# A change to a kernel

A Trainium2 kernel in Tile. Each change is traced through the code before it is run; then its result is given, and at the end why.

## The inputs

From the reference program:

~~~python
D_MODEL = 1024
BATCH = 1
SEQ = 512
DEPTH = 2
N_MIXERS = 2
N_CONV = (DEPTH + 1) // 2
N_ATTN = DEPTH // 2
CONV_WIDTH = 31
N_HEADS = 8
HEAD_DIM = D_MODEL // (2 * N_HEADS)
V_DIM = 2 * HEAD_DIM
Q_BLOCK = 128
NUM_BUCKETS = 32
MAX_EXACT = NUM_BUCKETS // 2
MAX_DISTANCE = 128
D_FF = int(math.ceil(8 * D_MODEL / 3 / 256) * 256)
PLE_DIM = 256
EPS = 1e-6
kernel_name = "hybrid_conformer_diffattn_trunk"
_drawn_inputs = setup_inputs
def setup_inputs(seed: int = 0) -> dict:
    key = jax.random.key(seed)
    ks = iter(jax.random.split(key, 64))
    f32 = jnp.float32
    def nrm(shape, scale):
        return jax.random.normal(next(ks), shape, f32) * scale
    def gain(shape):
        return 1.0 + nrm(shape, 0.05)
    D = D_MODEL
    return {
        "x": nrm((BATCH, SEQ, D), 1.0),
        "p": nrm((DEPTH, BATCH, SEQ, PLE_DIM), 1.0),
        "conv_norm_g": gain((N_CONV, D)),
        "conv_w_pw1": nrm((N_CONV, D, 2 * D), D ** -0.5),
        "conv_b_pw1": nrm((N_CONV, 2 * D), 0.02),
        "conv_dw_w": nrm((N_CONV, CONV_WIDTH, D), CONV_WIDTH ** -0.5),
        "conv_dw_b": nrm((N_CONV, D), 0.02),
        "conv_ln_g": gain((N_CONV, D)),
        "conv_ln_b": nrm((N_CONV, D), 0.02),
        "conv_w_pw2": nrm((N_CONV, D, D), D ** -0.5),
        "conv_b_pw2": nrm((N_CONV, D), 0.02),
        "attn_norm_g": gain((N_ATTN, D)),
        "attn_w_qkv": nrm((N_ATTN, D, 3 * D), D ** -0.5),
        "attn_q_norm_g": gain((N_ATTN, HEAD_DIM)),
        "attn_k_norm_g": gain((N_ATTN, HEAD_DIM)),
        "attn_lambda_q1": nrm((N_ATTN, HEAD_DIM), 0.1),
        "attn_lambda_k1": nrm((N_ATTN, HEAD_DIM), 0.1),
        "attn_lambda_q2": nrm((N_ATTN, HEAD_DIM), 0.1),
        "attn_lambda_k2": nrm((N_ATTN, HEAD_DIM), 0.1),
        "attn_sub_norm_g": gain((N_ATTN, V_DIM)),
        "attn_w_o": nrm((N_ATTN, D, D), D ** -0.5),
        "rel_bias": nrm((NUM_BUCKETS, N_HEADS), 0.5),
        "ffn_norm_g": gain((DEPTH, D)),
        "ffn_w_gate": nrm((DEPTH, D, D_FF), D ** -0.5),
        "ffn_w_up": nrm((DEPTH, D, D_FF), D ** -0.5),
        "ffn_w_down": nrm((DEPTH, D_FF, D), D_FF ** -0.5),
        "ple_norm_g": gain((DEPTH, D)),
        "ple_w_gate": nrm((DEPTH, D, D), D ** -0.5),
        "ple_w_proj": nrm((DEPTH, PLE_DIM, D), PLE_DIM ** -0.5),
    }
def setup_inputs(seed=0):
    import zlib
    import numpy as np
    out = dict(_drawn_inputs(seed))
    spreads = {}
    factors = {'conv_b_pw1': 3.077,
     'conv_ln_b': 3.371,
     'attn_q_norm_g': 3.123,
     'attn_k_norm_g': 3.233,
     'attn_lambda_k1': 2.939,
     'attn_lambda_k2': 4.573,
     'attn_sub_norm_g': 2.749,
     'ple_norm_g': 5.69}
    for name, (base, spread) in spreads.items():
        noise = np.random.default_rng([zlib.crc32(name.encode()), seed]).standard_normal(out[name].shape)
        drawn = base * np.exp(spread * noise) if base else spread * noise
        out[name] = __import__('jax').numpy.asarray(drawn.astype(out[name].dtype))
    for name, factor in factors.items():
        out[name] = (out[name] * factor).astype(out[name].dtype)
    return out
~~~

## The kernel

This version passes the check below. Parts that the changes do not touch are left out, as marked.

~~~python
import math
from functools import partial
from contextlib import ExitStack, nullcontext
import numpy as np
import concourse.bass as bass
import concourse.tile as tile
from concourse import mybir
from concourse._compat import with_exitstack
from concourse.masks import make_identity
F32 = mybir.dt.float32
F32R = mybir.dt.float32r
AF = mybir.ActivationFunctionType
ALU = mybir.AluOpType
AX = mybir.AxisListType
PSUM = bass.MemoryType.PSUM
DRAM = bass.MemoryType.DRAM
P = 128
S = 512
D = 1024
NC = D // P
NH = 8
DH = 64
KW = 31
DFF = 2816
FC = DFF // P
PARTS = [(0, 6), (6, 8), (14, 8)]
EPS = 1e-6
LAMBDA_INIT = 0.8 - 0.6 * math.exp(-0.3 * 1)
NEG = -1.0e30
RW = 640
VEC = {}
_at = 0
for _n, _c in (
    ("conv_g", 8), ("b_pw1", 16), ("dw_b", 8), ("ln_g", 8), ("ln_b", 8), ("b_pw2", 8),
    ("attn_g", 8), ("ffn_g0", 8), ("ffn_g1", 8), ("ple_g0", 8), ("ple_g1", 8),
    ("sub_g", 1), ("q_g", 1), ("k_g", 1),
):
    VEC[_n] = (_at, _c)
    _at += _c
NV = _at
SHIFT = 1
WARM = 9
ALONE = (7,)
CUTS = 2
LO_ON_POOL = (2, 4, 6)
PE_TAPS = (0, 0, 0, 0, 0, 0, 0, 4)
POOL_TAPS = (10, 0, 11, 0, 11, 0, 0, 7)
PHASED = (1, 3, 5, 6)
BETWEEN = ((), (0,), (), (1, 2), (), (3, 4), (), (5,))
BEHIND = ((), (), (), (), (), (), (), (6,))
NPH = 4
FG = P // NPH
LAGS = (KW + NPH - 2) // NPH + 1
LEAD = LAGS - 1
TAPS = []
for _c in range(NC):
    if _c in PHASED:
        TAPS += [(_c, g, m) for g in range(NPH) for m in (0, 4)] + [(_c, None, LAGS - 1)]
    else:
        TAPS += [(_c, j) for j in range(0, PE_TAPS[_c], 4)]
KDUP = "G"
HALVES = slice(0, DH), slice(DH, P)
LT = 2
LA = 4
PACK = True
OPS_AT = (1, 2, 4, 5)
HOOKS = {5: (None,), 6: (1, 3), 7: (0, 2, 4, 5)}
HT = S // 2
PACE1 = ("","s","ss","","","","","","","S","S","Ss","","Sss","sSss","sss","s")
GLO = 1
QKV = (("q", 0, (0, 0, 0, 0)), ("v", 0, (1, 1, 1, 2)), ("q", 1, (1, 1, 1, 2)), ("q", 2, (1, 1, 2, 1)), ("v", 1, (1, 1, 2, 2)), ("q", 3, (1, 1, 1, 1)))
PROJ1 = 16 + 2 + 8 + 2 * FC + 3 * NC + 8 + 4 * len(QKV)
@with_exitstack
def trunk(ctx, tc, xT, xtok, pT, wts, diag, dww, vec, rel, onehot, lamv, out):
    nc = tc.nc
    V, A, G, T = nc.vector, nc.scalar, nc.gpsimd, nc.tensor
    pool = ctx.enter_context(tc.tile_pool(name="sb", bufs=1))
    psum = ctx.enter_context(tc.tile_pool(name="ps", bufs=1, space=PSUM))
    dram = ctx.enter_context(tc.tile_pool(name="dr", bufs=1, space=DRAM))
    uid = [0]
    def sb(shape, tag, bufs, dt=F32):
        uid[0] += 1
        return pool.tile(shape, dt, tag=tag, name=f"{tag}_{uid[0]}", bufs=bufs)
    def ps(tag, bufs, shape=(P, S)):
        uid[0] += 1
        return psum.tile(list(shape), F32, tag=tag, name=f"{tag}_{uid[0]}", bufs=bufs)
    mm = lambda: ps("mm", 4)
    sc = lambda: ps("sc", 2)
    tp = lambda: ps("tp", 2)
    wk = lambda dt=F32, shape=(P, S): sb(list(shape), "wk", 4, dt)
    big = lambda dt=F32, shape=(P, S): sb(list(shape), "big", 5, dt)
    f = lambda ap: ap.bitcast(F32)
    vt = sb([P, 480], "vec", 1)[:, :NV]
    nc.scalar.dma_start(vt, vec)
    def col(name, i=0):
        a, _ = VEC[name]
        return vt[:, a + i : a + i + 1]
# ... lines 98 to 104 left out
    V.memset(meps, DH * EPS)
    t = wk()[:, 0:P]
    h = [sb([P, S], f"h{c}", 1) for c in range(NC)]
    V.memset(t, 1.0)
    V.tensor_copy(ones_r, t)
    t = tp()
    for k in range(WARM):
        T.matmul(t[:, 0:P], ident, ones, start=True, stop=True)
    wnext = [0]
    loaded = [None]
    def weight(n=1024, pieces=1, between=(), eng=V, after=(None, None), home=None, parts=None, bufs=1):
        i = wnext[0]
        wnext[0] += 1
        raw = sb([P, 1024], *(home or ("wraw", 2)))
        hi = sb([P, 1024], *((parts[0], bufs) if parts else ("whi", 4)), F32R)
        lo = sb([P, 1024], *((parts[1], bufs) if parts else ("wlo", 4)), F32R)
        for k in range(pieces):
            cut = slice(k * n // pieces, (k + 1) * n // pieces)
            loaded[0] = nc.sync.dma_start(raw[:, cut], wts[i, :, cut])
            if k < len(between):
                between[k]()
            with tc.issue_after(after[1].ins) if after[1] else nullcontext():
                A.copy(hi[:, cut], raw[:, cut])
            with tc.issue_after(after[0].ins) if after[0] else nullcontext():
                eng.tensor_tensor(lo[:, cut], raw[:, cut], f(hi[:, cut]), ALU.subtract)
        return hi, lo
    def mm3(acc, a, b, first, last, **kw):
        (ah, al), (bh, bl) = a, b
        T.matmul(acc, al, bh, start=first, stop=False, **kw)
        T.matmul(acc, ah, bh, start=False, stop=False, **kw)
        return T.matmul(acc, ah, bl, start=False, stop=last, **kw)
    def weight_in_h(i, c):
        raw = sb([P, 1024], "wraw", 2)
        nc.sync.dma_start(raw, wts[i])
        parts = [], []
        for k in range(2):
            cut = slice(k * S, (k + 1) * S)
            hi, lo = (sb([P, S], f"h{c + 2 * j + k}", 1, F32R) for j in range(2))
            A.copy(hi, raw[:, cut])
            V.tensor_tensor(lo, raw[:, cut], f(hi), ALU.subtract)
            parts[0].append(hi)
            parts[1].append(lo)
        return parts
    def wpart(w, k):
        return tuple(
            t[k // 4][:, (k % 4) * P : (k % 4 + 1) * P] if isinstance(t, list) else t[:, k * P : (k + 1) * P] for t in w
        )
    def both(t):
        return t[:, 0], t[:, 1]
    def row_sums(t):
        s = sb([P, P // 2], "r8", 2)[:, :4]
        V.tensor_reduce(out=s, in_=t.rearrange("p (b k) -> p b k", b=4), op=ALU.add, axis=AX.X)
        return s
    def split_scaled(src, scale, hi, lo):
        A.activation(hi, src, AF.Copy, scale=scale)
        V.scalar_tensor_tensor(lo, src, scale, f(hi), ALU.mult, ALU.subtract)
    class Norm:
        def __init__(self, g, acc_engine=None):
            self.g, self.u = g, []
            self.pool_lo = self.last_hi = None
            self.eng = acc_engine or G
        def split(self, c, home=None):
            hi, lo = home or both(sb([P, 2, S], f"A{c}", 1, F32R))
            split_scaled(h[c], col(self.g, c), hi, lo)
            self.u.append((hi, lo))
        def chunk(self, c):
            self.split(c)
            if c == 0:
                self.acc = sb([P, S], "acc", 1)
                A.activation(self.acc, h[c], AF.Square)
            else:
                sq = wk()
                self.square = A.activation(sq, h[c], AF.Square)
                self.last = self.eng.tensor_tensor(self.acc, self.acc, sq, ALU.add)
        def factors_of(self, sums):
            self.dg = diagonal(rsqrt_cols(sums, 4, 1.0 / D))
        def columns(self):
            t = tp()
            for b in range(4):
                cut = slice(b * P, (b + 1) * P)
                T.transpose(t[:, cut], self.acc[:, cut], ident)
            return rsqrt_cols(row_sums(t), 4, 1.0 / D)
        def diagonal(self):
            r = self.columns()
            rh = sb([P, P // 2], "r8", 2, F32R)[:, :4]
            rl = sb([P, P // 2], "v8", 2)[:, :4]
            V.tensor_copy(rh, r)
            V.tensor_tensor(rl, r, f(rh), ALU.subtract)
            self.dg = diagonal(f(rh), F32R), diagonal(rl, F32R)
        def rows(self):
            r = sb([P, S], "rb", 1)
            self.spread = spread(self.dg)
            last_rows[0] = A.copy(r, self.spread)
            return r
# ... lines 199 to 216 left out
    last_pow = [None]
    def rsqrt_cols(src, n, inv):
        v = sb([P, P // 2], "v8", 2)[:, :8]
        last_v[0] = V.tensor_scalar(v[:, :n], src, inv, EPS, ALU.mult, ALU.add)
        r = sb([P, P // 2], "r8", 2)[:, :8]
        last_pow[0] = G.tensor_tensor(r[:, :n], v[:, :n], mhalf[:, :n], ALU.pow)
        return r[:, :n]
    def diagonal(r, dt=F32):
        dg = wk(dt)
        V.tensor_tensor(
            dg.rearrange("p (b t) -> p b t", b=4),
            ident.unsqueeze(1).to_broadcast([P, 4, P]),
            r.unsqueeze(2).to_broadcast([P, 4, P]),
            ALU.mult,
        )
        return dg
    last_spread, last_rows = [None], [None]
    def spread(dg):
        t = tp()
        if not isinstance(dg, tuple):
            last_spread[0] = T.matmul(t, ones, dg, start=True, stop=True)
            return t
        for i, d in enumerate(dg):
            T.matmul(t, ones_r, d, start=i == 0, stop=i == 1)
        return t
    norm = Norm("conv_g")
    wnext[0] = 4
    def early_home(c):
        if c < 2:
            return both(sb([P, 2, S], f"B{c}", 1, F32R))
        if c < 5:
            return tuple(sb([P, S], f"D{2 * (c - 2) + i}", 1, F32R) for i in range(2))
        tags = ("wth", "wtl") if c < 7 else ("C1", "C1")
        return tuple(sb([P, S], t, 2, F32R) for t in tags)
    raws = [sb([P, 1024], "wraw", 2) for _ in range(2)] + [sb([P, 1024], f"B{i}", 1) for i in (2, 3)]
    first = [tuple(sb([P, 1024], t, 4, F32R) for t in ("whi", "wlo")) for _ in range(4)]
    pieces = slice(0, HT), slice(HT, S), slice(S, 1024)
    whole = slice(0, 1024)
    def load(c):
        nc.sync.dma_start(h[c], xT[c])
    def fetch(i, cut, eng=nc.sync):
        return eng.dma_start(raws[i][:, cut], wts[i, :, cut])
    fetch(1, pieces[0], nc.scalar)
    tokens_in = [sb([P, 2, S], f"B{4 + b}", 1) for b in range(4)]
    def load_tokens(b):
        nc.sync.dma_start(tokens_in[b], xtok[b].rearrange("p (j k) -> p j k", j=2))
# ... lines 263 to 280 left out
        dwt = sb([P, NC * KW], "C4", 2)
# ... lines 282 to 284 left out
    def square(b):
        t = tokens_in[b]
        A.activation(t, t, AF.Square, accum_out=sums_x[:, b : b + 1])
    def first_split(i, cut):
        hi, lo = first[i]
        A.copy(hi[:, cut], raws[i][:, cut])
        V.tensor_tensor(lo[:, cut], raws[i][:, cut], f(hi[:, cut]), ALU.subtract)
    with tc.manual_schedule(engines={V.engine, A.engine}):
# ... lines 293 to 310 left out
        norm.factors_of(sums_x)
    def pfeatures(layer, parts):
        for k, (hi, lo) in enumerate(parts):
            raw = sb([P, 1024], "wraw", 2)[:, :S]
            nc.sync.dma_start(raw, pT[layer, :, k * S : (k + 1) * S])
            A.copy(hi, raw)
            with tc.issue_after(last_part[0].ins) if layer == 0 else nullcontext():
                (G if layer == 0 else V).tensor_tensor(lo, raw, f(hi), ALU.subtract)
        return parts
    last_product = [None]
    def project(ph, m, w, o, step=lambda: None, gate=nullcontext):
        acc = mm()
        for k in range(2):
            with gate():
                last_product[0] = mm3(acc, wpart(w, 2 * (m % 4) + k), ph[k], k == 0, k == 1)
            step()
        last_copy[0] = A.copy(o, acc)
        return o
    last_copy = [None]
    y = [None] * NC
    PAD = KW - 1
# ... lines 332 to 340 left out
    def half(w):
        acc = mm()
        for k in range(NC):
            mm3(acc, wpart(w, k), norm.u[k], k == 0, k == NC - 1)
        return acc
    def wt(c, j):
        return dwt[:, c * KW + j : c * KW + j + 1]
    def after_weights(c):
        return tc.issue_after(pair_loads[c].ins)
    def pe_taps(c):
        acc = accs[c] = sc() if c < NC - 2 else mm()
# ... lines 352 to 362 left out
    def phased_in(c, src):
        d = dram.tile([P, S], F32, tag=f"pi{c}", name=f"pi{c}")
        nc.sync.dma_start(d, src)
        xs = ups[c] = sb([P, NPH, LEAD + P], "C1", 2)
        G.memset(xs[:, :, :LEAD], 0.0)
        for i in range(NPH):
            nc.sync.dma_start(
                xs[i * FG : (i + 1) * FG, :, LEAD:],
                bass.AP(d.tensor, d.offset + i * P, [[S, FG], [FG * S, NPH], [1, P]]),
            )
# ... lines 373 to 389 left out
                both_ = sb([P, 2, 4, P], "C5", 2)
# ... lines 391 to 399 left out
    def phased_taps(c, acc):
        with after_weights(c):
            mats, last = phased_mats(c)
        for g in range(NPH):
            for m in range(LAGS):
                w = last[:, g] if m == LAGS - 1 else mats[g][m // 4][:, m % 4]
                last_tap[0] = T.matmul(
                    acc[:, g * P : (g + 1) * P], w, ups[c][:, g, LEAD - m : LEAD - m + P],
                    start=(m == 0), stop=(m == LAGS - 1),
                )
    def phased_out(c):
        o = big()
        A.copy(o, accs[c])
        d = dram.tile([P, S], F32, tag=f"po{c}", name=f"po{c}")
# ... lines 414 to 421 left out
        def shift():
            V.scalar_tensor_tensor(
                both_[:, 0].rearrange(tok, r=NPH), both_[:, 1].rearrange("p (r n) -> p n r", r=NPH), col("dw_b", c),
                shrow.rearrange(tok, r=NPH), ALU.add, ALU.add,
            )
            y[c] = both_[:, 0]
# ... lines 428 to 436 left out
        up, acc = ups[c], accs[c]
# ... lines 438 to 455 left out
        def taps(js):
            for j in js:
                last = V.scalar_tensor_tensor(sum_, tap(j), wt(c, j), sum_, ALU.mult, ALU.add)
            return last
# ... lines 460 to 490 left out
    macc = sb([P, S], "acc", 1)
# ... lines 492 to 502 left out
        sq = sums["sq"] = wk()
        at = last_factor[0] if c > NC - 3 else outs[c + 1] if c > 3 else None
# ... lines 505 to 508 left out
        def add_square():
            last_sq[0] = G.tensor_tensor(sums["acc"], sums["acc"], sq, ALU.add)
# ... lines 511 to 519 left out
            def late_rest(acc, w, k):
                (ah, al), (bh, bl) = wpart(w, k), norm.u[k]
                T.matmul(acc, ah, bh, start=k == 0, stop=False)
                T.matmul(acc, ah, bl, start=False, stop=False)
                return T.matmul(acc, al, bh, start=False, stop=k == NC - 1)
# ... lines 525 to 539 left out
            ph = pfeatures(0, [(sb([P, S], t, 2, F32R), sb([P, S], t, 2, F32R)) for t in ("wth", "wtl")])
# ... lines 541 to 580 left out
            up = ups[c] = sb([P, S + PAD], "C0", 2)
# ... lines 582 to 590 left out
    pp = []
    pw = [weight(), weight(eng=G, after=(formed, None))]
    def factor(after, acc=None):
# ... lines 594 to 597 left out
            pw.append(sb([P, 2, S], "C4", 2))
# ... lines 599 to 613 left out
    sums["mean"] = tp()
    def turned_blocks(t, src):
        for b in range(4):
            cut = slice(b * P, (b + 1) * P)
            r = T.transpose(t[:, cut], src[:, cut], ident)
        return r
    parts = {}
    with tc.issue_after(last_product[0].ins):
        for n, t, src in (("m0", sc(), macc), ("s0", mm(), sums["acc"]), ("m1", sc(), y[NC - 1]), ("s1", mm(), sums["sq"])):
# ... lines 623 to 632 left out
    def reduced(i, n):
        out = col_sums[:, 4 * i : 4 * i + 4]
        V.tensor_reduce(out=out, in_=parts[n].rearrange("p (b k) -> p b k", b=4), op=ALU.add, axis=AX.X)
        return out
# ... lines 637 to 644 left out
    outer.append(weight(eng=G, after=(last_pow[0], None), home=("C5", 2), parts=("C2", "C3"), bufs=2))
    dg, drow, lrow = wk(), wk(), tp()
    def centre(c):
        V.scalar_tensor_tensor(y[c], sums["mean"], -1.0 / D, y[c], ALU.mult, ALU.add)
    def scaled_by_row(c):
        V.tensor_tensor(y[c], y[c], lrow, ALU.mult)
    def silu(out, c):
        return A.activation(out, y[c], AF.Silu, scale=col("ln_g", c), bias=col("ln_b", c))
    z = []
    def rest(c):
        return V.tensor_tensor(z[c][1], y[c], f(z[c][0]), ALU.subtract)
    with tc.manual_schedule(engines={V.engine, A.engine}):
# ... lines 657 to 677 left out
        for c in range(3, NC + 1):
# ... lines 679 to 686 left out
            if c == 3:
                third = lo, hi
    def linear(n_in, src, consume, group0=1, before=None, after=None, split={}, home=None, given={}, at={}):
        m = 0
        while m < NC:
# ... lines 692 to 718 left out
    norm = Norm("ffn_g0")
    def add_conv(m, acc):
        V.scalar_tensor_tensor(h[m], acc, col("b_pw2", m), h[m], ALU.add, ALU.add)
        norm.chunk(m)
    linear(NC, z, add_conv, 3, split={3: third, 4: (lo, None)}, given=dict(enumerate(outer)))
    def tops(tag):
        return lambda k: [sb([P, 4, HT], tag(k) if isinstance(tag(k), str) else tag(k)[j], 2, F32R) for j in range(2)]
    def lowers(j):
        tags = ("wth", "wtl") if j == 0 else ("bias", "bias")
        return [sb([P, 2, HT], t, 2, F32R) for t in tags]
    class Operands:
        def __init__(self, norm, spare):
            self.norm = norm
            self.tops, self.uppers, lowers = spare()
            self.low = []
            for j in range(2):
                lh, ll = lowers(j)
                self.low += [(lh[:, i], ll[:, i]) for i in range(2)]
            self.at = {n: [None] * 4 for n in ("B11", "B21", "B22", "T1", "T2", "T3", "T4")}
        def chunk(self, k, rb):
            ub = sb([P, 2, S], "B6", 1)
            u1, u2 = both(ub)
            for c, u in ((k, u1), (k + 4, u2)):
                V.scalar_tensor_tensor(u, h[c], col(self.norm.g, c), rb, ALU.mult, ALU.mult)
            (u11, u12), (u21, u22) = ((u[:, :HT], u[:, HT:]) for u in (u1, u2))
            hi1, lo1 = self.low[k]
            A.copy(hi1, u11)
            hi2, lo2 = self.uppers(k)
            A.copy(hi2, u2)
            t = sb([P, 4, HT], "B7", 1)
            V.tensor_tensor(t[:, 0], u12, u11, ALU.subtract)
            V.tensor_tensor(t[:, 1], u22, t[:, 0], ALU.subtract)
            V.tensor_tensor(t[:, 2], u22, u12, ALU.subtract)
            V.tensor_tensor(t[:, 3], u21, t[:, 1], ALU.subtract)
            hi, lo = self.tops(k)
            A.copy(hi, t)
            V.tensor_tensor(lo1, u11, f(hi1), ALU.subtract)
            self.at["B11"][k] = hi1, lo1
            V.tensor_tensor(lo2, u2, f(hi2), ALU.subtract)
            self.at["B21"][k] = hi2[:, :HT], lo2[:, :HT]
            self.at["B22"][k] = hi2[:, HT:], lo2[:, HT:]
            V.tensor_tensor(lo, t, f(hi), ALU.subtract)
            for i in range(4):
                self.at[f"T{i + 1}"][k] = hi[:, i], lo[:, i]
    class Unit:
        def __init__(self, n, first, raws):
            self.n, self.first = n, first
            self.raws = raws
            self.i = wnext[0]
            wnext[0] += 2
            self.w = {}
        def load(self):
            self.raw = []
            for j in range(2):
                raw = sb([P, 2, S], *(("wraw", 2) if self.raws == "wraw" else (f"A{j}", 1)))
                nc.sync.dma_start(raw, wts[self.i + j].rearrange("p (j k) -> p j k", j=2))
                self.raw.append(raw)
            self.sums = sb([P, 2, S], f"A{2 + self.n % 2}", 1)
            self.s3 = sb([P, 2, S], f"A{6 + self.n % 2}", 1)[:, 0]
        def two(self, src, a, b):
            hi, lo = sb([P, 2, S], "whi", 4, F32R), sb([P, 2, S], "wlo", 4, F32R)
            A.copy(hi, src)
            V.tensor_tensor(lo, src, f(hi), ALU.subtract)
            for j, n in enumerate((a, b)):
                self.w[n] = hi[:, j], lo[:, j]
        def prep(self, step):
            (r0, r1), s, s3 = self.raw, self.sums, self.s3
            if step == 0:
# ... lines 787 to 807 left out
            else:
                self.two(r1, "S4", "A22")
        def product(self, acc, w, b, first):
            for k in range(4):
                cut = slice(k * P, (k + 1) * P)
                mm3(acc, tuple(t[:, cut] for t in self.w[w]), self.b[b][k], first and k == 0, k == 3,
                    skip_group_check=True)
# ... lines 815 to 842 left out
        def start(self):
            self.out = big(), big()
        def ready(self, j, k):
            cut = slice(k * HT, (k + 1) * HT)
            src = self.a[:, :HT] if (j, k) == (1, 0) else self.out[j][:, cut]
            A.activation(self.out[j][:, cut], src, AF.Silu)
    class Up(Unit):
        def start(self):
            self.out = wk(), wk()
            self.done = [0, 0]
# ... lines 853 to 866 left out
    def ffn(norm, after, spare):
        rb = None
        ops = Operands(norm, spare)
        def units(n, hid):
            us = []
            for i in range(0, n, 2):
                g, u = Gate(2 * (i // 2), i == 0, "A"), Up(2 * (i // 2) + 1, False, "wraw")
                g.hid = hid
                u.gate, u.at, u.hid = g, i, hid
                us += [g, u]
            for x in us:
                x.b = ops.at
            return us
# ... lines 880 to 909 left out
        for at, (f0, n) in enumerate(PARTS):
# ... lines 911 to 937 left out
            def add(m, acc):
                V.tensor_tensor(h[m], acc, h[m], ALU.add)
                if at == len(PARTS) - 1:
                    after.chunk(m)
            hooks = {}
            if at < len(PARTS) - 1:
                n2 = PARTS[at + 1][1]
                now = wnext[0]
                wnext[0] += NC
                us = units(n2, [None] * n2)
                end = wnext[0]
                wnext[0] = now
                x = us[0]
                for m, steps in HOOKS.items():
                    hooks[m] = partial(lambda steps: [x.load() if k is None else x.prep(k) for k in steps], steps)
            linear(n, hid, add, 2, at=hooks)
            if hooks:
                wnext[0] = end
    def ple(norm, pp, after, last_cuts=1):
        def sums(m, cuts=1):
            w = weight()
            for i in range(cuts):
                cut = slice(i * S // cuts, (i + 1) * S // cuts)
                acc = mm()[:, cut]
                for k in range(NC):
                    mm3(acc, wpart(w, k), tuple(t[:, cut] for t in norm.u[k]), k == 0, k == NC - 1)
                yield m, acc, cut
        def gate(m, acc, cut):
            t = big()[:, cut]
            V.tensor_tensor(t, acc, rb[:, cut], ALU.mult)
            A.activation(t, t, AF.Sigmoid)
            V.tensor_tensor(t, t, pp[m][:, cut], ALU.mult)
            V.tensor_tensor(h[m][:, cut], h[m][:, cut], t, ALU.add)
            after(m, cut)
        first = list(sums(0))
        norm.diagonal()
        second = list(sums(1))
        rb = norm.rows()
        for part in first + second:
            gate(*part)
        for m in range(2, NC):
            for part in sums(m, last_cuts if m == NC - 1 else 1):
                gate(*part)
    def spare0():
        pairs = {1: ("C5", 2), 2: ("C5", 2), 3: ("C4", 2)}
        def uppers(k):
            if k == 0:
                return sb([P, S], "wth", 2, F32R), sb([P, S], "wtl", 2, F32R)
            return both(sb([P, 2, S], *pairs[k], F32R))
        return tops(lambda k: f"C{k}"), uppers, lowers
    n2 = Norm("ple_g0")
    ffn(norm, n2, spare0)
    norm = Norm("attn_g")
    ple(n2, pp, lambda m, cut: norm.chunk(m))
    rl = sb([33, NH], "big", 5)
    V.memset(rl, 1.0)
    oh = sb([33, RW], "C0", 2)
    with tc.issue_after(n2.square.ins):
        nc.scalar.dma_start(rl[0:32, :], rel)
        nc.scalar.dma_start(oh, onehot)
    brow = sb([NH, RW], "C1", 2)
    for k in range(2):
        t = tp()
        T.matmul(t[0:NH, 0 : RW // 2], rl, oh[:, k * (RW // 2) : (k + 1) * (RW // 2)], start=True, stop=True)
        V.tensor_copy(brow[:, k * (RW // 2) : (k + 1) * (RW // 2)], t[0:NH, 0 : RW // 2])
    scr = dram.tile([NH, RW], F32, tag="scr", name="scr")
    nc.scalar.dma_start(scr, brow)
    def bias(hd):
        b = sb([P, S], "bias", 2)
        nc.scalar.dma_start(b, bass.AP(scr.tensor, scr.offset + hd * RW, [[1, P], [1, S]]))
        return b
    lv = wk(F32, (P, 4, DH))
    nc.scalar.dma_start(lv, bass.AP(lamv.tensor, lamv.offset, [[0, P], [DH, 4], [1, DH]]))
    V.tensor_tensor(lv[:, 0:2], lv[:, 0:2], lv[:, 2:4], ALU.mult)
    lam = powers[:, 16:24]
    V.tensor_reduce(out=lam[:, 0:2], in_=lv[:, 0:2], op=ALU.add, axis=AX.X)
    A.activation(lam[:, 0:2], lam[:, 0:2], AF.Exp)
    V.tensor_tensor(lam[:, 2:3], lam[:, 1:2], lam[:, 0:1], ALU.subtract)
    V.tensor_scalar(lam[:, 3:4], lam[:, 2:3], -LAMBDA_INIT, None, ALU.add)
    mlam = lam[:, 3:4]
    gains = lam[:, 4:6]
    V.tensor_scalar(gains[:, 0:1], col("k_g"), float(DH) ** 0.5, None, ALU.mult)
    V.tensor_scalar(gains[:, 1:2], col("sub_g"), (1.0 - LAMBDA_INIT) * math.sqrt(P), None, ALU.mult)
    u = norm.u
    rcol = [None]
    def slab(n=0):
        ws = [weight(eng=G if i < n else V) for i in range(4)]
        return [
            tuple(t[:, j * S : (j + 1) * S] for t in ws[k])
            for k in range(4)
            for j in range(2)
        ]
    def tokens(ws, tb, between=()):
        acc = mm()
        for k in range(NC):
            a = tuple(t[:, tb * P : (tb + 1) * P] for t in u[k])
            mm3(acc, a, ws[k], k == 0, k == NC - 1)
            if k < len(between) and between[k]:
                between[k]()
        if rcol[0] is None:
            r = sb([P, 4], "rcol", 1)
            V.tensor_copy(r, norm.columns())
            rcol[0] = r
        return acc, rcol[0][:, tb : tb + 1]
    val = {}
    def values(s, ws, tb, between):
        acc, r = tokens(ws, tb, between)
        if tb % 2 == 0:
            val[s, tb // 2] = sb([P, 2, S], f"B{2 * s + tb // 2}", 1)
        A.activation(val[s, tb // 2][:, tb % 2], acc, AF.Copy, scale=r)
    qk = {}
    def unit(pair, ws, tb, between):
        if tb == 0:
            qk[pair] = [sb([P, 2, S], f"C{i}", 2, F32R) for i in range(6)]
            for c in range(2):
                with tc.issue_after(n2.last.ins):
                    G.memset(f(qk[pair][4 + c][HALVES[1 - c]]), 0.0)
        acc, r = tokens(ws, tb, between)
        q, sq = big(), wk()
        A.activation(sq, acc, AF.Square, scale=r)
        A.activation(q, acc, AF.Copy, scale=r)
        rs = sb([P, P // 2], "r8", 2)[:, :8]
        V.tensor_reduce(out=rs, in_=sq.rearrange("p (g d) -> p g d", g=8), op=ALU.add, axis=AX.X)
        G.tensor_tensor(rs, rs, meps, ALU.add)
        G.tensor_tensor(rs, rs, mhalf, ALU.pow)
        q3 = q.rearrange("p (g d) -> p g d", g=8)
        G.tensor_tensor(q3, q3, rs.unsqueeze(2).to_broadcast([P, 8, DH]), ALU.mult)
        return pair, tb, q
    def unit_end(pair, tb, q):
        t = tp()
        for i in range(4):
            turned[0] = T.transpose(t[:, i * P : (i + 1) * P], q[:, i * P : (i + 1) * P], ident)
        t4 = t.rearrange("p (h c t) -> p h c t", h=2, c=2)
        cut = slice(tb * P, (tb + 1) * P)
        qs, ks, kl = qk[pair][0:2], qk[pair][2:4], qk[pair][4:6]
        qg, kg = col("q_g"), gains[:, 0:1]
        for c in range(2):
            own, other = HALVES[c], HALVES[1 - c]
            A.activation(qs[c][own, :, cut], t4[own, :, 0], AF.Copy, scale=qg[own])
            A.activation(ks[c][own, :, cut], t4[own, :, 1], AF.Copy, scale=kg[own])
            if KDUP == "A":
                A.activation(ks[c][other, :, cut], t4[own, :, 1], AF.Copy, scale=kg[own])
            else:
                G.tensor_copy(ks[c][other, :, cut], f(ks[c][own, :, cut]))
        for c in range(2):
            own, other = HALVES[c], HALVES[1 - c]
            V.scalar_tensor_tensor(
                qs[c][other, :, cut], t4[own, :, 0], qg[own], f(qs[c][own, :, cut]), ALU.mult, ALU.subtract)
            V.scalar_tensor_tensor(
                kl[c][own, :, cut], t4[own, :, 1], kg[own], f(ks[c][own, :, cut]), ALU.mult, ALU.subtract)
    last_block = [None, None]
    late_e = {}
# ... lines 1090 to 1094 left out
    def stage_s(hd, qb):
# ... lines 1096 to 1098 left out
        n = (qb + 1) * P
        brev = bass.AP(b.tensor, b.offset + (S - 1) - (S - n), [list(b.ap[0]), [-1, n]])
        qs, ks, kl = qk[hd // 2][0:2], qk[hd // 2][2:4], qk[hd // 2][4:6]
        i = hd % 2
        if qb == 0:
            stats[hd] = sb([P, 4, 6], "st", 2)
        es, st = [], stats[hd][:, qb]
        for c in range(2):
            cut = slice(qb * P, (qb + 1) * P)
            if not PACK or n > S // 2:
                acc = sc()
# ... lines 1110 to 1124 left out
                e = sb([P, S], ("acc", "rb")[qb % 2], 1)
# ... lines 1126 to 1137 left out
    def stage_t(hd, qb):
        w_ = state[hd, qb]
        n = (qb + 1) * P
        t = tp()
        for k in range(qb + 1):
            T.transpose(t[:, k * P : (k + 1) * P], w_[:, k * P : (k + 1) * P], ident)
        wt_ = sb([P, S], ("wth", "wtl")[qb % 2], 2)
        last_block[1] = A.copy(wt_[:, :n], t[:, :n])
        state[hd, qb] = wt_
    oacc = {}
    osb = {}
    def stage_a(hd, qb):
        if qb == 0:
            oacc[hd] = mm()
        own = slice(qb * P, (qb + 1) * P)
        for k in range(qb + 1):
            T.matmul(
                oacc[hd][:, own], state[hd, qb][:, k * P : (k + 1) * P],
                val[hd // 4, k // 2][:, k % 2, (hd % 4) * P : (hd % 4 + 1) * P], start=(k == 0), stop=(k == qb),
            )
        if qb % 2 == 1:
            if qb == 1:
                osb[hd] = sb([P, S], f"D{hd % 6}", 1)
            two = slice((qb - 1) * P, (qb + 1) * P)
            V.tensor_copy(osb[hd][:, two], oacc[hd][:, two])
        if qb == 3:
            o_ = osb[hd]
            rs = sb([P, P // 2], "r8", 2)[:, :8]
            e0 = sb([P, 4], "r0", 1)
            A.activation(e0, stats[hd][:, :, 2], AF.Square, scale=math.sqrt(P * EPS))
            sq = wk()
            for k in range(4):
                cut = slice(k * P, (k + 1) * P)
                A.activation(sq[:, cut], o_[:, cut], AF.Square, accum_out=rs[:, k : k + 1])
            G.tensor_tensor(rs[:, 0:4], rs[:, 0:4], e0, ALU.add)
            G.tensor_tensor(rs[:, 0:4], rs[:, 0:4], mhalf[:, 0:4], ALU.pow)
            rs = rs[:, 0:4]
            o3 = o_.rearrange("p (g d) -> p g d", g=4)
            G.tensor_tensor(o3, o3, rs.unsqueeze(2).to_broadcast([P, 4, P]), ALU.mult)
    ot = {}
    def stage_o(hd):
        t = tp()
        for i in range(4):
            T.transpose(t[:, i * P : (i + 1) * P], osb[hd][:, i * P : (i + 1) * P], ident)
        hi, lo = both(sb([P, 2, S], f"A{hd}", 1, F32R))
        split_scaled(t, gains[:, 1:2], hi, lo)
        ot[hd] = (hi, lo)
    todo = [(hd, qb) for hd in range(NH) for qb in range(4)]
    todo.append(todo.pop(todo.index((NH - 2, 3))))
    todo.append(todo.pop(todo.index((NH - 1, 3))))
    stages = []
    for n in range(len(todo) + LA):
        for stage, at in ((stage_s, n), (stage_a, n - LA), (stage_t, n - LT)):
            if 0 <= at < len(todo):
                stages.append((n, partial(stage, *todo[at])))
    taken = [0]
    def take(blocks):
        taken[0] += blocks
        got = [s for n, s in stages if n < taken[0]]
        del stages[: len(got)]
        return got
    rest = [dram.tile([P, S], F32, tag=f"rest{c}", name=f"rest{c}") for c in range(NC)]
    def back(chunks):
        for c in chunks:
            h[c] = sb([P, S], f"h{c}", 1)
            nc.sync.dma_start(h[c], rest[c])
    waiting = None
    for what, at, pace in QKV:
        ws = slab(GLO if at > 0 else 0)
        for tb in range(4):
            between = take(pace[tb])
            between += [None] * (6 - len(between))
            if waiting:
                between.append(partial(unit_end, *waiting))
                waiting = None
            if what == "v":
                values(at, ws, tb, between)
            else:
                waiting = unit(at, ws, tb, between)
            if (what, at, tb) == ("q", 0, 1):
                ph = pfeatures(1, [both(sb([P, 2, S], t, 1, F32R)) for t in ("B4", "B5")])
            elif (what, at, tb) == ("q", 0, 2):
                n = wnext[0]
                wnext[0] = PROJ1
                pw = [weight(parts=("B6", "B7"))]
                wnext[0] = n
            elif (what, at) == ("v", 0):
                for c in (2 * tb, 2 * tb + 1):
                    nc.sync.dma_start(rest[c], h[c])
            elif (what, at, tb) == ("q", 2, 1):
                pw.append(weight_in_h(PROJ1 + 1, 0))
            elif (what, at, tb) == ("q", 2, 2):
                w_o1 = weight_in_h(PROJ1 + 3, 4)
            elif (what, at, tb) == ("q", 3, 1):
                wnext[0] = PROJ1 + 2
                w_o0 = weight(parts=("B0", "B1"))
                wnext[0] = PROJ1 + 4
    unit_end(*waiting)
    done, steps = [0], [0]
    def step():
        steps[0] += 1
        if stages:
            n, s = stages.pop(0)
            s()
        else:
            n = 99
        while done[0] < NH and n >= todo.index((done[0], 3)) + LA + 4 and steps[0] > max(4 * done[0] + 3, 3 * done[0] + 6):
            stage_o(done[0])
            done[0] += 1
    pp = []
    order = [(stage_s, 6, 1), (stage_a, 5, 1), (stage_t, 5, 3), (stage_a, 5, 2), (stage_s, 6, 2),
             (stage_s, 7, 0), (stage_s, 7, 1), (stage_a, 5, 3), (stage_t, 6, 0), (stage_a, 6, 0), (stage_t, 6, 1)]
    rank = {at: i for i, at in enumerate(order)}
    stages.sort(key=lambda s: rank.get((s[1].func, *s[1].args), len(order)))
    products = [0]
    def spaced():
        products[0] += 1
        for kind in PACE1[products[0]]:
            with tc.issue_after(last_product[0].ins) if kind == "S" else nullcontext():
                step()
    def gate():
        return tc.issue_after(last_score[0].ins) if products[0] > 8 else nullcontext()
    step()
    for m in range(NC):
        if m % 2 == 0:
            o2 = sb([P, 2, S], f"C{m // 2 + 2}", 2)
        with tc.issue_after(turned[0].ins) if m == 3 else nullcontext():
            pp.append(project(ph, m, pw[m // 4], o2[:, m % 2], spaced, gate))
    def heads_until(k):
        while done[0] <= k:
            step()
    norm = Norm("ffn_g1")
    back(range(4))
    def add_attn(m, acc):
        if m == 0:
            back(range(4, NC))
        V.tensor_tensor(h[m], acc, h[m], ALU.add)
        norm.chunk(m)
    order = {m: last_block for m in (2, 3, 4, 5)}
    linear(NC, ot, add_attn, 2, heads_until, step, split=order, given={0: w_o0, 1: w_o1})
    def spare1():
        def uppers(k):
            if k == 0:
                return sb([P, S], "wth", 2, F32R), sb([P, S], "wtl", 2, F32R)
            return [sb([P, S], f"D{2 * (k - 1) + j}", 1, F32R) for j in range(2)]
        homes = (("C0", "C0"), ("C1", "C1"), ("C2", "C3"), ("C4", "C5"))
        return tops(lambda k: homes[k]), uppers, lowers
    n2 = Norm("ple_g1")
    ffn(norm, n2, spare1)
    def store(m, cut):
        nc.sync.dma_start(out[m][:, cut], h[m][:, cut])
    ple(n2, pp, store, CUTS)
def _stationary(w):
    k, n = w.shape
    return w.reshape(k // P, P, n // P, P).transpose(2, 1, 0, 3).reshape(n // P, P, k)
def _moving(w):
    return w.reshape(4, 2, P, S).transpose(0, 2, 1, 3).reshape(4, P, 2 * S)
def _onehot():
    i = np.arange(RW)
    n = i - (P - 1)
    m = np.maximum(n, 1).astype(np.float32)
    large = 16 + (np.log(m / np.float32(16)) / np.float32(math.log(8)) * np.float32(16)).astype(np.int32)
    b = np.where(n < 16, np.maximum(n, 0), np.minimum(large, 31))
    oh = np.zeros((33, RW), np.float32)
    keep = n >= 0
    oh[b[keep], i[keep]] = 1.0
    oh[32, ~keep] = NEG
    return oh
def _layout(a):
    def pad(t):
        return np.concatenate([t, np.zeros(t.shape[:2] + (1024 - t.shape[2],), t.dtype)], 2) if t.shape[2] < 1024 else t
# ... lines 1309 to 1312 left out
    def proj(i):
        t = _stationary(a["ple_w_proj"][i])
        return [t[4 * j : 4 * j + 4].transpose(1, 0, 2).reshape(P, 1024) for j in range(2)]
    def ffn(i):
        g, u = _stationary(a["ffn_w_gate"][i]), _stationary(a["ffn_w_up"][i])
        r = []
        for f0, n in PARTS:
            plain = n if f0 == 0 else 0
            for c in range(f0, f0 + plain):
                r += [g[c], u[c]]
            for c in range(f0 + plain, f0 + n, 2):
                r += [g[c], g[c + 1], u[c], u[c + 1]]
            r += list(pad(_stationary(a["ffn_w_down"][i][f0 * P : (f0 + n) * P])))
        return r
# ... lines 1327 to 1331 left out
    for what, at, _ in QKV:
# ... lines 1333 to 1360 left out
    def chunks(v):
        return v.reshape(-1, P).T
    vecs = {
# ... lines 1364 to 1367 left out
        "q_g": np.tile(a["attn_q_norm_g"][0], 2), "k_g": np.tile(a["attn_k_norm_g"][0], 2),
# ... lines 1369 to 1374 left out
        "wts": np.stack(tiles),
# ... lines 1376 to 1382 left out
def kernel(**inputs):
# ... lines 1384 to 1387 left out
    ins = {
        k: nc.dram_tensor(f"in_{k}", v.shape, mybir.dt.from_np(v.dtype), kind="ExternalInput").ap()
        for k, v in arrays.items()
    }
    out = nc.dram_tensor("out_t", (NC, P, S), F32, kind="ExternalOutput").ap()
# ... lines 1393 to 1395 left out
    got = np.asarray(r.results[0]["out_t"])
    return np.ascontiguousarray(got.reshape(D, S).T)[None]
~~~

## The check

Each version is built for the chip and then run in the instruction-level simulator with its race detector on. The run must end, and the outputs must be finite and agree with the reference within bounds. A version can fail by a data race, a semaphore race, a deadlock, NaN or inf, wrong values, a read of memory that it has not written, or a refusal by the build. The simulator fills memory that was never written with NaN and refuses most reads of bytes that still belong to an earlier tile. Tile gives a tile its slot at its first write; tiles of one tag take their slots in the order in which the code first writes them, while other ready work may be reordered; a deadlock over slots is found when the kernel is built.

## Change 1, to the kernel above

~~~diff
--- before.py
+++ after.py
@@ -68,7 +68,7 @@
 HT = S // 2
 PACE1 = ("","s","ss","","","","","","","S","S","Ss","","Sss","sSss","sss","s")
 GLO = 1
-QKV = (("q", 0, (0, 0, 0, 0)), ("v", 0, (1, 1, 1, 2)), ("q", 1, (1, 1, 1, 2)), ("q", 2, (1, 1, 2, 1)), ("v", 1, (1, 1, 2, 2)), ("q", 3, (1, 1, 1, 1)))
+QKV = (("q", 0, ()), ("v", 0, ()), ("q", 1, (1, 1, 2, 2)), ("q", 2, (1, 1, 2, 1)), ("v", 1, (1, 1, 2, 2)), ("q", 3, (1, 1, 1, 1)))
 PROJ1 = 16 + 2 + 8 + 2 * FC + 3 * NC + 8 + 4 * len(QKV)
 @with_exitstack
 def trunk(ctx, tc, xT, xtok, pT, wts, diag, dww, vec, rel, onehot, lamv, out):
@@ -988,7 +988,43 @@
     n2 = Norm("ple_g0")
     ffn(norm, n2, spare0)
     norm = Norm("attn_g")
-    ple(n2, pp, lambda m, cut: norm.chunk(m))
+    mixed = [None] * 4
+    def token_sums(k):
+        g1, g2 = col("attn_g", k), col("attn_g", k + 4)
+        u2 = big()
+        A.activation(u2, h[k + 4], AF.Copy, scale=g2)
+        t = sb([P, 4, HT], f"B{k % 2}", 1)
+        V.scalar_tensor_tensor(t[:, 0], h[k][:, HT:], g1, u2[:, HT:], ALU.mult, ALU.add)
+        V.scalar_tensor_tensor(t[:, 1], h[k][:, :HT], g1, t[:, 0], ALU.mult, ALU.subtract)
+        V.tensor_tensor(
+            t[:, 2:4], t[:, 1:2].to_broadcast([P, 2, HT]), u2.rearrange("p (j t) -> p j t", j=2), ALU.add)
+        if k < 3:
+            tags = ("C0", "C1"), ("C2", "C3"), ("C4", "C5")
+            parts = [tuple(sb([P, 4, HT], x, 2, F32R) for x in tags[k])]
+        else:
+            parts = [tuple(sb([P, 2, HT], x, 2, F32R) for x in ("wth", "wtl")) for _ in range(2)]
+        n = 4 // len(parts)
+        for i, (hi, lo) in enumerate(parts):
+            A.copy(hi, t[:, i * n : (i + 1) * n])
+        for i, (hi, lo) in enumerate(parts):
+            V.tensor_tensor(lo, t[:, i * n : (i + 1) * n], f(hi), ALU.subtract)
+        mixed[k] = [(parts[i // n][0][:, i % n], parts[i // n][1][:, i % n]) for i in range(4)]
+    W = {}
+    def load_block(n, i, tags):
+        W[n] = []
+        for k, tag in enumerate(tags):
+            raw = sb([P, 1024], *tag)
+            nc.sync.dma_start(raw, wts[i + k])
+            W[n].append(raw)
+    SLABS = PROJ1 - 4 * len(QKV)
+    def after_gate(m, cut):
+        norm.chunk(m)
+        if m > 3:
+            token_sums(m - 4)
+        at = {1: ("11", SLABS, ("B2", "B3")), 3: ("21", SLABS + 2, ("B4", "B5")), 5: ("12", SLABS + 4, ("B6", "B7"))}
+        if m in at:
+            n, i, tags = at[m]
+            load_block(n, i, [(t, 1) for t in tags])
     rl = sb([33, NH], "big", 5)
     V.memset(rl, 1.0)
     oh = sb([33, RW], "C0", 2)
@@ -1002,6 +1038,9 @@
         V.tensor_copy(brow[:, k * (RW // 2) : (k + 1) * (RW // 2)], t[0:NH, 0 : RW // 2])
     scr = dram.tile([NH, RW], F32, tag="scr", name="scr")
     nc.scalar.dma_start(scr, brow)
+    ple(n2, pp, after_gate)
+    load_block("22", SLABS + 6, [("wraw", 2)] * 2)
+    wnext[0] = SLABS + 8
     def bias(hd):
         b = sb([P, S], "bias", 2)
         nc.scalar.dma_start(b, bass.AP(scr.tensor, scr.offset + hd * RW, [[1, P], [1, S]]))
@@ -1027,6 +1066,11 @@
             for k in range(4)
             for j in range(2)
         ]
+    def factors():
+        if rcol[0] is None:
+            r = sb([P, 4], "rcol", 1)
+            V.tensor_copy(r, norm.columns())
+            rcol[0] = r
     def tokens(ws, tb, between=()):
         acc = mm()
         for k in range(NC):
@@ -1034,10 +1078,6 @@
             mm3(acc, a, ws[k], k == 0, k == NC - 1)
             if k < len(between) and between[k]:
                 between[k]()
-        if rcol[0] is None:
-            r = sb([P, 4], "rcol", 1)
-            V.tensor_copy(r, norm.columns())
-            rcol[0] = r
         return acc, rcol[0][:, tb : tb + 1]
     val = {}
     def values(s, ws, tb, between):
@@ -1046,16 +1086,25 @@
             val[s, tb // 2] = sb([P, 2, S], f"B{2 * s + tb // 2}", 1)
         A.activation(val[s, tb // 2][:, tb % 2], acc, AF.Copy, scale=r)
     qk = {}
+    def open_pair(pair):
+        qk[pair] = [sb([P, 2, S], f"C{i}", 2, F32R) for i in range(6)]
+        for c in range(2):
+            with tc.issue_after(n2.last.ins):
+                G.memset(f(qk[pair][4 + c][HALVES[1 - c]]), 0.0)
     def unit(pair, ws, tb, between):
         if tb == 0:
-            qk[pair] = [sb([P, 2, S], f"C{i}", 2, F32R) for i in range(6)]
-            for c in range(2):
-                with tc.issue_after(n2.last.ins):
-                    G.memset(f(qk[pair][4 + c][HALVES[1 - c]]), 0.0)
+            open_pair(pair)
         acc, r = tokens(ws, tb, between)
-        q, sq = big(), wk()
-        A.activation(sq, acc, AF.Square, scale=r)
-        A.activation(q, acc, AF.Copy, scale=r)
+        return unit_norm(pair, tb, acc, r)
+    def unit_norm(pair, tb, acc, r):
+        sq = wk()
+        if r is None:
+            q = acc
+            A.activation(sq, q, AF.Square)
+        else:
+            q = big()
+            A.activation(sq, acc, AF.Square, scale=r)
+            A.activation(q, acc, AF.Copy, scale=r)
         rs = sb([P, P // 2], "r8", 2)[:, :8]
         V.tensor_reduce(out=rs, in_=sq.rearrange("p (g d) -> p g d", g=8), op=ALU.add, axis=AX.X)
         G.tensor_tensor(rs, rs, meps, ALU.add)
@@ -1183,6 +1232,8 @@
         split_scaled(t, gains[:, 1:2], hi, lo)
         ot[hd] = (hi, lo)
     todo = [(hd, qb) for hd in range(NH) for qb in range(4)]
+    for i, at in enumerate([(0, 0), (0, 1), (1, 0), (1, 1), (0, 2), (0, 3), (1, 2), (1, 3)]):
+        todo[i] = at
     todo.append(todo.pop(todo.index((NH - 2, 3))))
     todo.append(todo.pop(todo.index((NH - 1, 3))))
     stages = []
@@ -1201,29 +1252,107 @@
         for c in chunks:
             h[c] = sb([P, S], f"h{c}", 1)
             nc.sync.dma_start(h[c], rest[c])
-    waiting = None
-    for what, at, pace in QKV:
+    waiting = []
+    def ends():
+        got = [partial(unit_end, *w) for w in waiting]
+        waiting.clear()
+        return got
+    def block_pair():
+        forms = {}
+        def form(n, src):
+            forms[n] = []
+            for raw in src:
+                hi, lo = sb([P, 1024], "whi", 4, F32R), sb([P, 1024], "wlo", 4, F32R)
+                A.copy(hi, raw)
+                V.tensor_tensor(lo, raw, f(hi), ALU.subtract)
+                forms[n] += [(hi[:, j * S : (j + 1) * S], lo[:, j * S : (j + 1) * S]) for j in range(2)]
+        def sums_of(out, a, b, op):
+            for o, x, y_ in zip(out, a, b):
+                G.tensor_tensor(o, x, y_, op)
+        halves = slice(0, HT), slice(HT, S)
+        at = {
+            "A11": [tuple(t[:, halves[0]] for t in u[k]) for k in range(4)],
+            "A12": [tuple(t[:, halves[0]] for t in u[k + 4]) for k in range(4)],
+            "A22": [tuple(t[:, halves[1]] for t in u[k + 4]) for k in range(4)],
+        }
+        for i, n in enumerate(("S1", "S2", "S4", "S3")):
+            at[n] = [mixed[k][i] for k in range(4)]
+        def product(acc, a, b, j, first, between=()):
+            between = list(between)
+            cut = slice(j * P, (j + 1) * P)
+            for k in range(4):
+                mm3(acc, tuple(t[:, cut] for t in at[a][k]), forms[b][k], first and k == 0, k == 3, skip_group_check=True)
+                if between:
+                    between.pop(0)()
+            for step in between:
+                step()
+        for c in range(NC):
+            nc.sync.dma_start(rest[c], h[c])
+        open_pair(0)
+        r = lambda tb: rcol[0][:, tb : tb + 1]
+        form("1", W["11"])
+        sums_of(W["11"], W["12"], W["11"], ALU.subtract)
+        a, x, y_, p1, p5, u2 = ([None] * 2 for _ in range(6))
+        for j in range(2):
+            a[j] = mm()
+            product(a[j], "A11", "1", j, True)
+        form("2", W["21"])
+        sums_of(W["12"], W["22"], W["12"], ALU.subtract)
+        for j in range(2):
+            x[j] = mm()
+            product(x[j], "A12", "2", j, True)
+            if j == 0:
+                factors()
+                for i in range(2):
+                    p1[i] = big()
+                    A.activation(p1[i], a[i], AF.Copy, scale=r(i))
+            V.scalar_tensor_tensor(p1[j], x[j], r(j), p1[j], ALU.mult, ALU.add)
+            waiting.append(unit_norm(0, j, p1[j], None))
+        form("5", W["11"])
+        sums_of(W["11"], W["11"], W["22"], ALU.subtract)
+        for j in range(2):
+            y_[j] = mm()
+            product(y_[j], "S1", "5", j, True)
+            p5[j] = sb([P, S], f"D{2 + j}", 1)
+            A.activation(p5[j], y_[j], AF.Copy, scale=r(2 + j))
+        form("6", W["11"])
+        sums_of(W["11"], W["11"], W["21"], ALU.add)
+        for j in range(2):
+            product(a[j], "S2", "6", j, False, ends() if j == 0 else take(1))
+            u2[j] = sb([P, S], f"D{4 + j}", 1)
+            A.activation(u2[j], a[j], AF.Copy, scale=r(j))
+        form("3", W["22"])
+        val[0, 0] = sb([P, 2, S], "B0", 1)
+        for j in range(2):
+            product(y_[j], "S4", "3", j, False, take(1 if j == 0 else 0))
+            V.scalar_tensor_tensor(val[0, 0][:, j], y_[j], r(j), u2[j], ALU.mult, ALU.add)
+        form("7", W["12"])
+        val[0, 1] = sb([P, 2, S], "B1", 1)
+        for j in range(2):
+            product(a[j], "S3", "7", j, False)
+            V.scalar_tensor_tensor(val[0, 1][:, j], a[j], r(2 + j), p5[j], ALU.mult, ALU.add)
+        form("4", W["11"])
+        for j in range(2):
+            product(a[j], "A22", "4", j, False, take(1))
+            waiting.append(unit_norm(0, 2 + j, a[j], r(2 + j)))
+    block_pair()
+    for what, at, pace in QKV[2:]:
         ws = slab(GLO if at > 0 else 0)
         for tb in range(4):
             between = take(pace[tb])
             between += [None] * (6 - len(between))
-            if waiting:
-                between.append(partial(unit_end, *waiting))
-                waiting = None
+            between += ends()
             if what == "v":
                 values(at, ws, tb, between)
             else:
-                waiting = unit(at, ws, tb, between)
-            if (what, at, tb) == ("q", 0, 1):
+                waiting.append(unit(at, ws, tb, between))
+            if (what, at, tb) == ("q", 1, 0):
                 ph = pfeatures(1, [both(sb([P, 2, S], t, 1, F32R)) for t in ("B4", "B5")])
-            elif (what, at, tb) == ("q", 0, 2):
+            elif (what, at, tb) == ("q", 1, 1):
                 n = wnext[0]
                 wnext[0] = PROJ1
                 pw = [weight(parts=("B6", "B7"))]
                 wnext[0] = n
-            elif (what, at) == ("v", 0):
-                for c in (2 * tb, 2 * tb + 1):
-                    nc.sync.dma_start(rest[c], h[c])
             elif (what, at, tb) == ("q", 2, 1):
                 pw.append(weight_in_h(PROJ1 + 1, 0))
             elif (what, at, tb) == ("q", 2, 2):
@@ -1232,7 +1361,8 @@
                 wnext[0] = PROJ1 + 2
                 w_o0 = weight(parts=("B0", "B1"))
                 wnext[0] = PROJ1 + 4
-    unit_end(*waiting)
+    for end in ends():
+        end()
     done, steps = [0], [0]
     def step():
         steps[0] += 1
~~~

### Trace

1. The diff in order.
- `QKV`: pace tuples for q0 and v0 emptied; q1 becomes `(1, 1, 2, 2)`.
- `token_sums`: new tiles in `big`, `B0`/`B1`, `C0`..`C5`, `wth`/`wtl`, computed from `h`.
- `load_block`: raw weights in `B2`..`B7` and `wraw`; `after_gate` drives `token_sums` and the loads into `B2`..`B7`.
- The bias rows (`rl`, `oh`, `brow`, `scr`) now come before `ple`.
- `factors`, `open_pair` and `unit_norm` are split out of `tokens` and `unit`.
- `todo[0..7]` is reordered.
- `block_pair` replaces the q0 and v0 loops with seven products; `waiting` becomes a list, emptied by `ends()`.

2. Weight indices. `SLABS = PROJ1 - 4 * len(QKV)` removes 24 tiles, so it is the first q0 tile. A slab is four tiles of two k each. "11" is tiles 0,1 (q, k 0..3), "21" is 2,3 (q, k 4..7), "12" is 4,5 (v, k 0..3), "22" is 6,7. Afterwards `wnext[0] = SLABS + 8` is the q1 slab. These agree.

3. Is the seven-product algebra right? From `token_sums`, t0 = A21+A22, t1 = A11-t0, t2 = A12+t1 and t3 = A22+t1 = A11-A21. The weights: W11 becomes B12-B11, then that minus B22, then plus B21; W12 becomes B22-B12.
 - x gives P2, so p1 = r(P1+P2) = q for tokens 0..255.
 - "S2" times "6" has both signs flipped, hence +P6, so a = P1+P6.
 - y = P5+P3, so `val[0, 0]` = r(P1+P6+P5+P3), the v rows of the first half.
 - a + S3(B22-B12), plus p5, is the v rows of the second half.
 - "4" is B21-T2, which equals -T4, so a becomes q of the second half.
 The labels at "S4","S3" match i = 2,3. The arithmetic is correct.

4. PSUM. `a[0]`, `a[1]`, `x[0]`, `x[1]` fill the four `mm` slots; each x is released after its V read and y follows. The "S2", "S3" and "A22" products use start False onto `a[j]`, whose bits were set by "A11" with start True. The PSUM page says a matmul without `first_mm` adds where the bit is set, and allows a synchronised read in the middle of a group. Each live tile has its own bank, so no other group's start clears it.

5. Operands of `unit_norm` with r None: q is `p1[j]` in SBUF, so the in-place `G.tensor_tensor(q3, ...)` does not touch PSUM. In the other branch q is a `big` tile. `factors()` is called in the x loop at j = 0 before any `r(...)` is used. Nothing is illegal here.

6. Slots for the mixed operands. `token_sums(0..2)` hold one slot of each of `C0`..`C5`; `open_pair(0)` takes the other. `open_pair(1)` waits for the "S3" products, which come earlier. `token_sums(3)` takes both slots of `wth` and of `wtl`; the first `stage_t` is written in the "A22" products, after "S1", "S2", "S4" and "S3" have been written. No cycle appears. Where layer 0's `pp` lives is in left-out lines, so the `B` release order in `ple` is not decided here.

7. Moved bias rows: `n2.square` exists once `ffn` has run `after.chunk`, so the `issue_after` has its target. `bias()` still reads `scr` later than it is written.

8. Attention blocks inside `block_pair`, with `taken` from 0. "S2" j=0 runs `ends()`: `unit_end(0, 0)` and `unit_end(0, 1)` are written after its first two k. "S2" j=1 takes 1: n = 0, `stage_s(0, 0)`. "S4" j=0 takes 1: n = 1, `stage_s(0, 1)`; j=1 takes 0. "A22" j=0 evaluates `take(1)`: n = 2, `stage_s(1, 0)` and `stage_t(0, 0)`. "A22" j=1: n = 3, `stage_s(1, 1)` and `stage_t(0, 1)`. All four score blocks need only token blocks 0 and 1 of pair 0, which are written. `taken` is 4 at the end.

9. What about token blocks 2 and 3? `waiting.append(unit_norm(0, 2 + j, ...))` only queues them, and `block_pair` ends with (0, 2) and (0, 3) in `waiting`. `unit_norm` writes `sq`, `q` and `rs`; the writes to `qs[c][own, :, cut]`, `ks` and `kl[c][own, :, cut]` stand only in `unit_end`.

10. First trip of the loop over `QKV[2:]`: q1, tb 0, pace 1. `between = take(1)` makes `taken` 5 and returns n = 4: `stage_s(*todo[4])`, `stage_a(*todo[0])`, `stage_t(*todo[2])`. `todo[4]` is (0, 2) by the new order. Three entries are padded to six, then `between += ends()` puts `unit_end(0, 2)` at index 6 and `unit_end(0, 3)` at index 7. `tokens` calls `between[k]()` after product k, so `stage_s(0, 2)` is traced after k = 0 and its operands' writers only after k = 6.

11. Does anything else write block 2 first? `stage_s(0, 2)` has n = 384, `cut = slice(256, 384)` and operands `qk[0][0:2]`, `[2:4]`, `[4:6]`. `open_pair(0)` memsets only the opposite halves of `qk[0][4]` and `qk[0][5]`; columns 256..383 of `qs` and of `ks` have no writer before index 6. The matmul lines of `stage_s` are partly left out, but `acc = sc()` for these operands stands inside it. Tile builds dependencies from traced accesses, so a read traced before the write cannot wait for it; the write becomes a later one ordered after the read.

12. Was this order respected before the change? In the old code q0 had no takes, and v0's first trip took (0, 0) while `unit_end(0, 3)` stood at index 6; (0, 3) was n = 3, taken in v0's tb 3. For pair 1, (2, 0) was n = 8, in q1's tb 3, after `unit_end(1, 0)` at tb 1. So each score block used to follow its operands; only the new pairing breaks it. Later, (0, 3) at n = 5 is in q1 tb 1, after both ends, and is fine.

13. What does the early read meet? The `C0`..`C3` slots of `qk[0]` were used by earlier tiles (the FFN operands among them), and columns 256..383 of the new tiles are unwritten at that point. The simulator refuses most reads of bytes that still belong to an earlier tile. This holds on every schedule, since only a read-before-write edge exists. It comes before any numeric comparison. The forecast is a refused read of unwritten tile bytes by the scores of `stage_s(0, 2)`; wrong values or NaN would rank behind it.

Verdict before the run: it reads memory that it has not written, or goes out of bounds (chance of passing: 6 in 100).

### Result

The version read memory that it had not written, or went out of bounds.

~~~text
RuntimeError: Attempt to read data for sbuf tensor C0_906_5557 (id: 779) accessed memory that's potentially conflicting with
  - C0_375_1975 (line 83, id: 324)
  - C0_809_5101 (line 83, id: 694)
~~~

## Trying a fix

Step 10 found this fault. `C0_906_5557` is likely `qk[0][0]`, read by `stage_s(0, 2)` before `unit_end(0, 2)` writes it; `C0_375_1975` and `C0_809_5101` are likely its slot's earlier tiles. The q1 pace must take nothing in its first trip.

~~~diff
--- before.py
+++ after.py
@@ -69,5 +69,5 @@
 PACE1 = ("","s","ss","","","","","","","S","S","Ss","","Sss","sSss","sss","s")
 GLO = 1
-QKV = (("q", 0, ()), ("v", 0, ()), ("q", 1, (1, 1, 2, 2)), ("q", 2, (1, 1, 2, 1)), ("v", 1, (1, 1, 2, 2)), ("q", 3, (1, 1, 1, 1)))
+QKV = (("q", 0, ()), ("v", 0, ()), ("q", 1, (0, 2, 2, 2)), ("q", 2, (1, 1, 2, 1)), ("v", 1, (1, 1, 2, 2)), ("q", 3, (1, 1, 1, 1)))
 PROJ1 = 16 + 2 + 8 + 2 * FC + 3 * NC + 8 + 4 * len(QKV)
 @with_exitstack
~~~

Trip 0 now writes both waiting ends at indices 6 and 7; trip 1 takes n = 4 and 5, six stages, with `unit_end(1, 0)` seventh of eight places. The total stays six, so later trips keep their blocks. `stats[2]` is still opened at n = 8, before head 0's last use at n = 9, but no cycle shows. The main risk is a fault hidden so far in values or races. Chance of passing: 84 in 100.

The patched version passed the check.

The pass confirms that the order of writers and scores was the fault. It does not name the tensor of the message, which stays an inference; the patched version was not run on a chip. The patch cures the fault by moving the three attention stages of q1's first trip to its second. "The q1 pace must take nothing in its first trip" is too strong: tracing `unit_end(0, 2)` ahead of `stage_s(0, 2)` in that trip would also give the read its writer.

## Why change 1 failed

Tile orders a read only after writes already traced. Here `stage_s(0, 2)` was traced before `unit_end(0, 2)`, and the check refused its read of bytes still belonging to an earlier tile. On a chip the scores would use stale operands, so the values would be wrong (not run). In the passing kernel one `unit_end` waited at a time, and (0, 2) was taken in v0's tb 2, after its writer.

The trace in hindsight. The forecast was right. Steps 9 to 11 decided it, and they hold. Step 11 rests partly on `stage_s`, whose operand lines are partly left out; the `C0` tensor in the message supports it. Step 6 left the `B` release order open because the home of layer 0's `pp` is not printed; the patched version, with only the q1 pace changed, passes, which settles that doubt for the simulator and bears out the algebra and PSUM reuse of steps 3 and 4. No second fault showed.

To carry over. When a change queues deferred writers or moves their writers or readers, list the trace position of each writer and first reader in the next trip, since appending `ends()` after `take` can place the writers behind the reader.
